# A change to a kernel

A Trainium2 kernel in raw Bass. Each change is traced through the code before it is run; then its result is given, and at the end why.

## The inputs

From the reference program:

~~~python
D_MODEL = 1024
BATCH = 1
SEQ = 1024
DEPTH = 2
N_MIXERS = 3
NORM_EPS = 1e-6
ROPE_THETA = 10000.0
RET_HEADS = 4
RET_QK_DIM = D_MODEL // RET_HEADS
RET_V_DIM = 2 * D_MODEL // RET_HEADS
RET_CHUNK = 128
LRU_WIDTH = -(-(4 * D_MODEL // 3) // 256) * 256
LRU_BLOCKS = 8
LRU_BLOCK_W = LRU_WIDTH // LRU_BLOCKS
LRU_C = 8.0
CONV_WIDTH = 4
SWA_HEAD_DIM = 64
SWA_Q_HEADS = D_MODEL // SWA_HEAD_DIM
SWA_KV_HEADS = 4
SWA_GROUP = SWA_Q_HEADS // SWA_KV_HEADS
SWA_WINDOW = 128
SWA_BLOCK = 128
FFN_HIDDEN = -(-(8 * D_MODEL // 3) // 256) * 256
N_RET = len(range(0, DEPTH, N_MIXERS))
N_LRU = len(range(1, DEPTH, N_MIXERS))
N_SWA = len(range(2, DEPTH, N_MIXERS))
kernel_name = 'hybrid_retention_rglru_swa_sink_decoder'
~~~

The reference program's inputs, by name, type and shape:

~~~text
x: float32 [1, 1024, 1024]
positions: int32 [1, 1024]
mix_norm: float32 [2, 1024]
ffn_norm: float32 [2, 1024]
final_norm: float32 [1024]
ret_w_in: float32 [1, 1024, 6144]
ret_w_out: float32 [1, 2048, 1024]
lru_w_in: float32 [1, 1024, 3072]
lru_conv_w: float32 [1, 4, 1536]
lru_conv_b: float32 [1, 1536]
lru_w_r: float32 [1, 8, 192, 192]
lru_b_r: float32 [1, 8, 192]
lru_w_i: float32 [1, 8, 192, 192]
lru_b_i: float32 [1, 8, 192]
lru_lambda: float32 [1, 1536]
lru_w_out: float32 [1, 1536, 1024]
swa_w_qkv: float32 [0, 1024, 1536]
swa_b_qkv: float32 [0, 1536]
swa_sinks: float32 [0, 16]
swa_w_out: float32 [0, 1024, 1024]
swa_b_out: float32 [0, 1024]
ffn_w_gu: float32 [2, 1024, 5632]
ffn_w_down: float32 [2, 2816, 1024]
~~~

## The kernel

This version passes the check below. Parts that the changes do not touch are left out, as marked.

~~~python
from contextlib import ExitStack
import concourse.bass as bass
from concourse import mybir
from concourse.alu_op_type import AluOpType as ALU
ACT = mybir.ActivationFunctionType
AX_X = mybir.AxisListType.X
F32 = mybir.dt.float32
F32R = mybir.dt.float32r
I32 = mybir.dt.int32
P = 128
D = 1024
S = 1024
KT = D // P
SB = S // P
BANK = 512
EPS = 1e-6
HEADS = 4
DK = D // HEADS
DV = 2 * D // HEADS
LRU = 1536
BLOCK_W = LRU // 8
GT = 3
GROUPS = LRU // (GT * P)
FFN = 2816
CT = 2
CHUNKS = FFN // (CT * P)
RING = 3
SCORES = ([(c, P * c, BANK - P * c) for c in range(4)]
          + [(c, q, 256) for c in range(4) for q in (512, 768)]
          + [(c, P * c, S - P * c) for c in range(4, 8)])
SCORE_AT = [sum(n for _, _, n in SCORES[:i]) for i in range(len(SCORES))]
SCORE_COLS = sum(n for _, _, n in SCORES)
MEETS = [(0, 1), (0, 1, 2), (1, 2)]
J_QK, J_G, J_S, J_V, J_O, J_T, J_W = 0, 8, 16, 32, 40, 48, 56
HEAD_JOBS = 72
NORM_JOBS = 16
JB_RET = NORM_JOBS
JB_RET_END = JB_RET + HEADS * HEAD_JOBS
JB_NORM = {0: 0, 2: JB_RET_END}
# ... lines 40 to 46 stand in the diff
H_OF = (H_Q11, H_T1, H_T3, H_T2, H_Q21, H_T4, H_Q22)
BANK_OF = (0, 1, 2, 3, 0, 1, 2)
PRODUCTS = 7
F_UNITS, F_MM, F_EV, F_SUMS = 2 * PRODUCTS + 4, 2 * PRODUCTS + 18, 2 * PRODUCTS + 16, 8
E_T5, E_T7, E_T6, E_G1, E_C21, E_C12, E_G2 = range(7)
UNIT_EV = tuple(range(14)) + (14, 22, 23, 31)
PLACES = [(u, p) for u in range(2) for p in range(PRODUCTS)]
PLACES_FIRST = [(0, 0), (1, 0), (0, 4), (1, 4)] + [(u, p) for u in range(2) for p in (1, 2, 3, 5, 6)]
AT = {up: i for i, up in enumerate(PLACES)}
AT_FIRST = {up: i for i, up in enumerate(PLACES_FIRST)}
FOUR = range(4)
HN_ACT = ([(w, k) for k in FOUR for w in ("Q11h", "q11")] + [(w, k) for k in FOUR for w in ("Q21h", "q21")]
          + [("q12", 0), ("q12", 1), ("T1h", 0), ("q12", 2), ("T1h", 1), ("q12", 3), ("T1h", 2), ("T1h", 3)]
          + [("Q22h", 0), ("Q22h", 1), ("T3h", 0), ("Q22h", 2), ("T3h", 1), ("Q22h", 3), ("T3h", 2), ("T3h", 3)]
          + [("T2h", k) for k in FOUR] + [("T4h", k) for k in FOUR])
HN_DVE = ([("Q11l", k) for k in FOUR] + [("Q21l", k) for k in FOUR]
          + [("T1", 0), ("T1", 1), ("T1l", 0), ("T1", 2), ("T1l", 1), ("T1", 3), ("T1l", 2), ("T1l", 3)]
          + [("T3", k) for k in FOUR] + [("T2", k) for k in FOUR] + [("Q22l", k) for k in FOUR]
          + [("T2l", 2), ("T2l", 3)]
          + [("T4", 0), ("T4", 1), ("T4l", 0), ("T4", 2), ("T4l", 1), ("T4", 3), ("T4l", 2), ("T4l", 3)])
HN_POOL = [("T3l", k) for k in FOUR] + [("T2l", 0), ("T2l", 1)]
HX_DVE, HX_ACT = 12, 4
HT_BANK = (4, 5, 6, 7, 4, 5, 6, 7, 1, 2, 3, 5, 6, 7, 2, 3)
FIRST, FIRST_LRU = (0, 2), (0, 1)
DVE_BLOCKS = 5
ACT_BLOCKS = SB - DVE_BLOCKS
C_MIX, C_FFN, C_CONV, C_CONVB, C_BR, C_BI, C_LAM = 0, 16, 32, 80, 92, 104, 116
class Tally:
    def __init__(self, sem):
        self.sem, self.base, self.n, self.turn, self.per = sem, 0, 0, None, 0
    def loop(self, turn, per):
        self.turn, self.per, self.start = turn, per, self.n
    def end(self, turns):
        assert self.n - self.start == self.per, (self.n - self.start, self.per)
        self.n = self.start + self.per * turns
        self.turn = None
    def up(self, ins):
# ... lines 84 to 88 left out
def build(nc, x, positions, mix_norm, ffn_norm, final_norm, ret_w_in, ret_w_out, lru_w_in, lru_conv_w,
# ... lines 90 to 92 left out
    with ctx:
# ... lines 94 to 97 left out
        X = sb("residual", SB * D)
# ... lines 99 to 110 left out
        fa_hi, fa_lo = over(0, "f_act_hi", CT * S, F32R), over(32, "f_act_lo", CT * S, F32R)
# ... lines 112 to 123 left out
        h_hi, h_lo = sb("h_hi", KT * S, F32R), sb("h_lo", KT * S, F32R)
        raw = sb("w_raw", RING * 512)
        w_hi, w_lo = sb("w_hi", RING * 512, F32R), sb("w_lo", RING * 512, F32R)
# ... lines 127 to 129 left out
        with ExitStack() as one:
            xn = sb("xn", SB * D, F32, one)
        a_hi, a_lo = sb("a_hi", 4096, F32R), sb("a_lo", 4096, F32R)
# ... lines 133 to 143 left out
        rope_dram = nc.dram_tensor("rope_tables", (2, P, S), F32, kind="Internal").ap()
        def bank(e, a=0, n=BANK):
            return ps[:, (e % 8) * BANK + a:(e % 8) * BANK + a + n]
# ... lines 147 to 149 left out
        def f_unit(j, last=False):
# ... lines 151 to 155 left out
            c = slice(j % RING * 512, (j % RING + 1) * 512)
            return f_hi[:, c], f_lo[:, c]
        def out_unit(j, extra):
            ring = RING if extra is ro else 2
            if j < ring:
                c = slice(j * 512, (j + 1) * 512)
                return w_hi[:, c], w_lo[:, c]
# ... lines 163 to 175 left out
        def by_halves(n, nh, s):
            return (JB_RET_END if n == 1 else JB_LRU_END) - 16 + s // 4 * 8 + nh * 4 + s % 4
        def hn_at(order, what, k, layer):
            return layer * len(order) + order.index((what, k)) + 1
        def h_cut(form, k):
            return slice(form * 2048 + k * 512, form * 2048 + (k + 1) * 512)
        def t_cut(k):
            return slice(k * 512, (k + 1) * 512)
# ... lines 184 to 190 left out
        def norm_turns(n):
            if n == 0 or n % 2:
                return [(0, 4, (1, 3, 0, 6)[n]), (4, SB, (2, 4, 0, 7)[n])]
            return [(0, SB, 5)] if n < 4 else [(s, s + 1, 8 + s) for s in range(SB)]
# ... lines 195 to 198 left out
        spare = [xn[:, c:c + 512] for c in (GT * S, GT * S + 512, 4096 + GT * S)]
# ... lines 200 to 202 left out
        x_in = [sem(f"x_in{i}") for i in range(SB)]
        vec_in, pos_in, fn_in = sem("vec_in"), sem("pos_in"), sem("fn_in")
        raw_in = [sem(f"raw_in{i}") for i in range(RING)]
        w_rounded, w_ready, w_begun = sem("w_rounded"), sem("w_ready"), sem("w_begun")
        ident_ready, vec_T, cols_ready = sem("ident_ready"), sem("vec_T"), sem("cols_ready")
        psum_full, psum_free = sem("psum_full"), sem("psum_free")
# ... lines 209 to 233 left out
        l_scan, y_out, y_rounded, y_ready = (
            sem("l_scan"), sem("y_out"), sem("y_rounded"), sem("y_ready"))
# ... lines 236 to 238 left out
        def _(sp):
            for s in range(SB):
# ... lines 241 to 250 left out
            sp.dma_start(pos[:], positions.to_broadcast([P, S])).then_inc(pos_in, 16)
            sp.dma_start(invf[:], inv_freq).then_inc(pos_in, 16)
            def load(slot, src, ready):
                if ready is not None:
                    sp.wait_ge(w_ready, ready)
# ... lines 256 to 314 left out
            sp.wait_ge(psum_full, JB_RET + (HEADS - 1) * HEAD_JOBS + J_O)
            ffn(0)
            def gates(g, w, n, behind=None):
# ... lines 318 to 324 left out
                for dst, src in pieces:
                    if behind is not None and dst is pieces[-1][0]:
                        sp.wait_ge(w_ready, behind)
                    sp.dma_start(dst, src).then_inc(wri_in, 16)
            def into(g, gate, u0, waited=False, restart=False):
                for j in range(6):
                    tile, kh = j // 2, j % 2
                    src = rows(lru_w_in[0], kh, (0 if gate else LRU) + g * (GT * P) + tile * P)
                    load(j % RING, src, None if waited and j == 0 else last(u0 + j, j, restart))
            def outof(g, u0):
                for j in range(6):
                    nh, k = j // 3, j % 3
                    src = lru_w_out[0][bass.ds(g * (GT * P) + k * P, P), nh * 512:(nh + 1) * 512]
                    load(j % RING, src, last(u0 + j, j, False))
# ... lines 339 to 343 left out
            with sp.Fori(1, GROUPS) as g:
                u0 = UB_LRU + g * 18 - 6
                into(g, False, u0)
                gates(g, lru_w_r, 2 * g, last(u0 + 6, 0, False))
                into(g, True, u0 + 6, waited=True)
                gates(g, lru_w_i, 2 * g + 1)
                outof(g - 1, u0 + 12)
            outof(GROUPS - 1, UB_LRU + GROUPS * 18 - 6)
            sp.wait_ge(psum_full, JB_LRU + L_FIRST + (GROUPS - 2) * L_TURN + L_OUT)
            ffn(1)
            sp.wait_ge(f_mm, chunk_no(1, CHUNKS - 1) * F_MM + AT[1, 0] + 1)
            sp.dma_start(fn[:], final_norm.rearrange("(a n) -> a n", a=1).to_broadcast([P, D]))\
              .then_inc(fn_in, 16)
            for s in range(SB):
                sp.wait_ge(out_ready, s + 1)
                sp.dma_start(out[0, s * P:(s + 1) * P, :], X[:, s * D:(s + 1) * D]).then_inc(out_done, 16)
            sp.wait_ge(out_done, 16 * SB)
        @block.gpsimd
        def _(pool):
            nc.gpsimd.memset(ident[:], 0.0).then_inc(ident_ready, 1)
            pool.wait_ge(ident_ready, 1)
            nc.gpsimd.affine_select(out=ident[:], in_=ident[:], compare_op=ALU.not_equal, fill=1.0, base=0,
                                    pattern=[[-1, P]], channel_multiplier=1).then_inc(ident_ready, 1)
            def touch(col):
                nc.gpsimd.tensor_tensor(small[:, 62:63], col, col, ALU.subtract)
            def split(slot, loads, u, used, place=None):
                cut = slice(slot * 512, (slot + 1) * 512)
                hi, lo = (w_hi[:, cut], w_lo[:, cut]) if place is None else place
                pool.wait_ge(raw_in[slot], loads)
                if used is not None:
                    pool.wait_ge(w_begun, used)
                touch(raw[:, slot * 512:slot * 512 + 1])
                nc.gpsimd.tensor_copy(hi, raw[:, cut]).then_inc(w_rounded, 1)
                pool.wait_ge(w_rounded, u + 1)
                nc.gpsimd.tensor_tensor(lo, raw[:, cut], hi.bitcast(F32), ALU.subtract).then_inc(w_ready, 1)
            def head(h, first, last=False):
                for j in range(HEAD_UNITS):
                    u, slot, place = h * HEAD_UNITS + j, j % RING, None
                    used = None if first and j < RING else u if j < 2 else u - 1
                    if last and j >= HEAD_UNITS - 8 + RING:
                        pool.wait_ge(psum_full, JB_RET + h * HEAD_JOBS + J_T)
                        used, place = None, out_unit(j - (HEAD_UNITS - 8), ro)
                    split(slot, 16 * (h * (11 if slot < 2 else 10) + j // RING + 1), u, used, place)
            head(0, True)
            with pool.Fori(1, HEADS - 1) as h:
                head(h, False)
            head(HEADS - 1, False, True)
            landed = [HEADS * (11 if slot < 2 else 10) for slot in range(RING)]
            def units(n, u0, before, restart=False, last=False):
# ... lines 393 to 399 stand in the diff
                hi, lo = f_unit(j, last)
                pool.wait_ge(f_whi, units + j + 1)
                nc.gpsimd.tensor_tensor(lo, src, hi.bitcast(F32), ALU.subtract).then_inc(f_wready, 1)
            def f_add(out, one, other, op):
                nc.gpsimd.tensor_tensor(out, one, other, op).then_inc(f_summed, 1)
            def tile_units(n, u):
                units, sums, j = n * F_UNITS, n * F_SUMS + 4 * u, PRODUCTS * u
                p11, p21, p22, p12 = (f_in_raw(4 * u + i) for i in range(4))
                one, two = f_in_sum(0), f_in_sum(1)
                landed = 16 * ((2 * n + 1) if u == 0 else n + 1)
                pool.wait_ge(f_in[4 * u + 1], landed)
                pool.wait_ge(f_in[4 * u + 2], landed)
                pool.wait_ge(f_wready, units + j - (0 if j else 4))
                f_add(one, p21, p22, ALU.add)
                f_lo_of(units, j, p11)
                pool.wait_ge(f_summed, sums + 1)
                f_add(p21, p11, p21, ALU.subtract)
                f_lo_of(units, j + 1, one)
                pool.wait_ge(f_wready, units + j + 1)
                f_add(two, one, p11, ALU.subtract)
                f_lo_of(units, j + 2, p21)
                pool.wait_ge(f_in[4 * u + 3], landed)
                pool.wait_ge(f_summed, sums + 3)
                pool.wait_ge(f_wready, units + j + 2)
                f_add(one, two, p12, ALU.subtract)
                f_lo_of(units, j + 3, two)
                pool.wait_ge(f_summed, sums + 4)
                f_lo_of(units, j + 4, p12)
                f_lo_of(units, j + 5, p22)
                f_lo_of(units, j + 6, one)
            def first_units(layer):
                n = chunk_no(layer, 0)
                units, sums = n * F_UNITS, n * F_SUMS
                raws = [[f_in_raw(4 * u + i) for i in range(4)] for u in range(2)]
                one, two = f_in_sum(0), f_in_sum(1)
                def landed(u, i):
                    pool.wait_ge(f_in[4 * u + i], 16 * ((2 * n + 1) if u == 0 else n + 1))
# ... lines 437 to 444 left out
                def sum_1(u):
                    landed(u, 1)
                    landed(u, 2)
                    f_add(one, raws[u][1], raws[u][2], ALU.add)
# ... lines 449 to 511 left out
            def gates(g, n, at):
                pool.wait_ge(wri_in, 64 * (n + 1))
                touch(wri_raw[:, 0:1])
                cut = slice(at * 1152, (at + 1) * 1152)
# ... lines 516 to 523 left out
            with pool.Fori(1, GROUPS) as g:
                u0 = UB_LRU + g * 18 - 6
                now = [n + g * 6 - 2 for n in landed]
                units(6, u0, now)
                pool.wait_ge(psum_full, JB_LRU + L_FIRST + (g - 1) * L_TURN + 1)
                gates(g, 2 * g, 0)
                units(6, u0 + 6, [n + 2 for n in now])
                gates(g, 2 * g + 1, 1)
                units(6, u0 + 12, [n + 4 for n in now])
            units(6, UB_LRU + GROUPS * 18 - 6, [n + GROUPS * 6 - 2 for n in landed], last=True)
            ffn(1)
        @block.tensor
        def _(pe):
            def free(e):
                pe.wait_ge(psum_free, e - 7)
            def three(o, l_hi, l_lo, r_hi, r_lo, start, stop, begins=False, onto=False):
                m = nc.tensor.matmul(o, l_hi, r_hi, start=start, stop=False, skip_group_check=onto)
                if begins:
                    m.then_inc(w_begun, 1)
                nc.tensor.matmul(o, l_hi, r_lo, start=False, stop=False, skip_group_check=onto)
                return nc.tensor.matmul(o, l_lo, r_hi, start=False, stop=stop, skip_group_check=onto)
            def rows_unit(j, u, kh, banks):
                pe.wait_ge(w_ready, u + 1)
                for kk in range(4):
                    w = slice((j % RING) * 512 + kk * P, (j % RING) * 512 + (kk + 1) * P)
                    for hf in range(2):
                        r = slice((kh * 4 + kk) * S + hf * 512, (kh * 4 + kk) * S + (hf + 1) * 512)
                        m = three(bank(banks[hf]), w_hi[:, w], w_lo[:, w], h_hi[:, r], h_lo[:, r],
                                  kh == 0 and kk == 0, kh == 1 and kk == 3, kk == 0 and hf == 0)
                        if kh == 1 and kk == 3:
                            m.then_inc(psum_full, 1)
            def cols_unit(j, u, k, nk, l_hi, l_lo, at, e0, base, ready=None):
                pe.wait_ge(w_ready, u + 1)
                w = slice((j % RING) * 512, (j % RING + 1) * 512)
                for s in range(SB):
                    if k == 0:
                        free(base + e0 + s)
# ... lines 561 to 563 left out
                    m = three(bank(e0 + s), l_hi[:, c:c + P], l_lo[:, c:c + P], w_hi[:, w], w_lo[:, w],
                              k == 0, k == nk - 1, s == 0)
                    if k == nk - 1:
                        m.then_inc(psum_full, 1)
            def tile_rows(j, u, base, banks, wait):
                free(base + wait)
                rows_unit(j, u, 0, banks)
                rows_unit(j + 1, u + 1, 1, banks)
            def out_by_halves(n, extra, nk, u0, l_hi, l_lo, ready, meanwhile):
                for half in range(2):
                    for nh in range(2):
                        for k in range(nk):
                            j = nh * nk + k
                            if half == 0:
                                pe.wait_ge(w_ready, u0 + j + 1)
# ... lines 579 to 581 left out
                            for i in range(4):
# ... lines 583 to 587 left out
                                c = k * S + (half * 4 + i) * P
                                m = three(bank(b), l_hi[:, c:c + P], l_lo[:, c:c + P], w_h, w_l,
                                          k == 0, k == nk - 1, half == 0 and i == 0)
                                if k == nk - 1:
                                    m.then_inc(psum_full, 1)
                            if half:
                                meanwhile(nh, k)
            def norm_and_tile(n, u0, banks):
                e0 = JB_NORM[n]
                def transposes(k):
                    for hf in range(2):
# ... lines 599 to 614 left out
                        m.then_inc(psum_full, 1)
                def products(k):
                    pe.wait_ge(psum_free, e0 + 2 * k + 2)
                    if k % 4 == 0:
                        pe.wait_ge(w_ready, u0 + k // 4 + 1)
                    w = slice(k * P, (k + 1) * P)
                    for hf in range(2):
                        r = slice(k * S + hf * 512, k * S + (hf + 1) * 512)
                        m = three(bank(banks[hf]), w_hi[:, w], w_lo[:, w], h_hi[:, r], h_lo[:, r],
                                  k == 0, k == KT - 1, k % 4 == 0 and hf == 0)
                        if k == KT - 1:
                            m.then_inc(psum_full, 1)
# ... lines 627 to 635 left out
            def head(h, first, last=False):
# ... lines 637 to 643 left out
                for k in range(KT):
                    cols_unit(8 + k, ub + 8 + k, k, KT, h_hi, h_lo, k * S, J_G, base)
                for i, (c, q, n) in enumerate(SCORES):
                    if i == 0:
                        pe.wait_ge(qk_ready, h * 8 + 8)
                    free(base + J_S + i)
                    for d in range(2):
                        kc, qc = (2 + d) * S + c * P, d * S + q
                        m = three(bank(J_S + i, 0, n), a_hi[:, kc:kc + P], a_lo[:, kc:kc + P],
                                  a_hi[:, qc:qc + n], a_lo[:, qc:qc + n], d == 0, d == 1)
                    m.then_inc(psum_full, 1)
                for k in range(KT):
                    cols_unit(16 + k, ub + 16 + k, k, KT, h_hi, h_lo, k * S, J_V, base)
                pe.wait_ge(s_ready, h * 16 + 16)
                for s in range(SB):
                    free(base + J_O + s)
                    pe.wait_ge(psum_free, base + J_V + s + 1)
                    for c in range(s + 1):
                        i = next(i for i, (cc, q, n) in enumerate(SCORES) if cc == c and q <= s * P < q + n)
                        a = SCORE_AT[i] + s * P - SCORES[i][1]
                        m = three(bank(J_O + s), b_hi[:, a:a + P], b_lo[:, a:a + P],
                                  a_hi[:, c * 512:(c + 1) * 512], a_lo[:, c * 512:(c + 1) * 512],
                                  c == 0, c == s)
                    m.then_inc(psum_full, 1)
                for s in range(SB):
                    free(base + J_T + s)
                    pe.wait_ge(o_ready, h * 8 + s + 1)
                    for d in range(4):
                        m = nc.tensor.transpose(bank(J_T + s, d * P, P),
                                                R3[:, s * 512 + d * P:s * 512 + (d + 1) * P], ident[:])
                    m.then_inc(psum_full, 1)
# ... lines 675 to 680 left out
                for nh in range(2):
                    for k in range(4):
                        j = 24 + nh * 4 + k
                        cols_unit(j, ub + j, k, 4, b_hi, b_lo, k * S, J_W + nh * 8, base,
# ... lines 685 to 727 left out
            def product(n, u, p, at=AT):
# ... lines 729 to 731 left out
                for k in range(4):
                    w, r = slice(k * P, (k + 1) * P), h_cut(form, k)
                    m = three(f_bank(u, p), w_h[:, w], w_l[:, w], H_hi[:, r], H_lo[:, r],
# ... lines 735 to 779 left out
            def ffn(layer):
                def tile(n, u):
                    for p in range(PRODUCTS):
                        if p < 4:
                            pe.wait_ge(f_ev, n * F_EV - SB + 4 * u + p + 1)
                        again(n, u, p)
                        product(n, u, p)
                def down(n, nh, k, s, w, fresh):
                    if k == 0:
                        pe.wait_ge(f_ev, fresh)
                    at = k * S + s * P
                    b = (s if w is None else 2 * s + nh) % 8
                    w_h, w_l = f_unit(2 * PRODUCTS + 2 * nh + k, w is not None)
                    return three(ps[:, b * BANK:(b + 1) * BANK], fa_hi[:, at:at + P], fa_lo[:, at:at + P],
# ... lines 794 to 800 left out
                def chunk(c, first=False, last=False):
# ... lines 802 to 808 left out
                    if last:
# ... lines 810 to 818 left out
                        for s in range(4, SB):
# ... lines 820 to 825 left out
                    for nh in range(2):
                        for k in range(CT):
                            pe.wait_ge(f_wready, n * F_UNITS + 2 * PRODUCTS + 2 * nh + k + 1)
                            for s in range(SB):
# ... lines 830 to 832 left out
                                if k or s == SB - 1:
# ... lines 834 to 840 left out
            def lru_into(u0, base, e0, first=False):
                for tile in range(GT):
                    e = e0 + 2 * tile
                    if first and tile == 0:
                        norm_and_tile(2, u0, FIRST_LRU)
                    else:
                        tile_rows(2 * tile, u0 + 2 * tile, base, (e, e + 1), e + 1)
            def lru_gates(g, base, e0, u_hi, u_lo):
                pe.wait_ge(wri_ready, 2 * g + 2)
                for hf in range(2):
                    for tile in range(GT):
                        for m_i in range(2):
                            e = e0 + (hf * GT + tile) * 2 + m_i
                            free(base + e)
                            if hf == 0 and m_i == 0 and tile < 2:
                                pe.wait_ge(u_ready, 3 * g + 2 + tile)
                            for kt in MEETS[tile]:
                                w = slice(m_i * 1152 + kt * 384 + tile * P, m_i * 1152 + kt * 384 + (tile + 1) * P)
                                r = slice(kt * S + hf * 512, kt * S + (hf + 1) * 512)
                                m = three(bank(e), wri_hi[:, w], wri_lo[:, w], u_hi[:, r], u_lo[:, r],
                                          kt == MEETS[tile][0], kt == MEETS[tile][-1])
                            m.then_inc(psum_full, 1)
            def lru_outof(g, u0, base, e0, nh, y_hi, y_lo):
                for k in range(GT):
                    j = nh * 3 + k
                    if nh == 0:
                        pe.wait_ge(y_ready, g * 6 + k + 4)
                    cols_unit(j, u0 + j, k, GT, y_hi, y_lo, k * S, e0, base)
            lru_into(UB_LRU, JB_LRU, 0, True)
            lru_into(UB_LRU + 6, JB_LRU, 6)
            lru_gates(0, JB_LRU, 12, a_hi, a_lo)
            with pe.Fori(1, GROUPS - 1) as g:
                base, u0 = JB_LRU + L_FIRST + (g - 1) * L_TURN, UB_LRU + g * 18 - 6
                lru_into(u0, base, 0)
                lru_into(u0 + 6, base, 6)
                for nh in range(2):
                    lru_outof(g - 1, u0 + 12, base, L_OUT + 8 * nh, nh, a_hi, a_lo)
                lru_gates(g, base, L_RI, a_hi, a_lo)
# ... lines 879 to 887 stand in the diff
            ffn(1)
        @block.scalar
        def _(act):
            def full(e):
                act.wait_ge(psum_full, e + 1)
            def square_rows(s, half, into=None):
                c = s * D + half * 512
                into = r3(s) if into is None else into
                nc.scalar.activation(into, X[:, c:c + 512], ACT.Square,
                                     accum_out=ssq[:, half * 8 + s:half * 8 + s + 1]).then_inc(n_sq, 1)
            def load_sqrt():
                nc.scalar.activation(small[:, 71:72], ident[:, 0:1], ACT.Sqrt)
            def stats(n):
                if n:
                    load_sqrt()
                    for s in range(SB):
                        added(act, n, 0, s)
                        square_rows(s, 0)
                for first, end, turn in norm_turns(n):
                    for s in range(first, end):
                        if n == 0:
                            act.wait_ge(x_in[s], 16)
                            square_rows(s, 0)
                        else:
                            added(act, n, 1, s)
                            act.wait_ge(n_sq, 16 * n - 8 + s + 1)
                            square_rows(s, 1)
                    act.wait_ge(n_var, turn)
                    nc.scalar.activation(rstd[:, first:end], ssq[:, first:end],
                                         ACT.Sqrt, bias=eps, scale=1.0 / D).then_inc(n_root, 1)
            def norm(n):
                stats(n)
                def scaled(half):
                    for s in range(DVE_BLOCKS, SB):
                        c = s * D + half * 512
                        nc.scalar.activation(xn[:, c:c + 512], X[:, c:c + 512], ACT.Copy,
                                             scale=rstd[:, s:s + 1]).then_inc(xn_act, 1)
# ... lines 925 to 928 left out
                for k in range(KT):
                    for hf in range(2):
# ... lines 931 to 933 left out
                        nc.scalar.activation(h_hi[:, k * S + hf * 512:k * S + (hf + 1) * 512], nbank(n, i),
# ... lines 935 to 938 left out
            for i in range(2):
# ... lines 940 to 942 left out
                nc.scalar.activation(R3[:, (1 - i) * S:(2 - i) * S], scr[:, (2 + i) * S:(3 + i) * S],
                                     ACT.Sin).then_inc(rope_in, 16)
                act.wait_ge(rope_in, 16 * (i + 1))
                act.dma_start(rope_dram[i], R3[:, (1 - i) * S:(2 - i) * S]).then_inc(rope_saved, 16)
            def head(h, first):
                base = JB_RET + h * HEAD_JOBS
                if not first:
                    act.wait_ge(psum_full, base)
                    act.dma_start(R3[:, 0:S], rope_dram[1]).then_inc(rope_in, 16)
                    act.dma_start(R3[:, S:2 * S], rope_dram[0]).then_inc(rope_in, 16)
                act.dma_start(dk[:], decay[bass.ds(h, 1)].rearrange("a p n -> (a p) n")).then_inc(decay_in, 16)
                for i in range(8):
                    pair, hf, d = i // 4, (i // 2) % 2, i % 2
                    act.wait_ge(rope_out, h * 8 + i + 1)
                    c = (2 * pair + d) * S + hf * 512
                    nc.scalar.activation(a_hi[:, c:c + 512], (t(0), t(1), t(2), r3(7))[i % 4], ACT.Copy)\
                        .then_inc(qk_rounded, 1)
                for s in range(SB):
# ... lines 961 to 965 left out
                    nc.scalar.activation(t(s % 3), bank(J_G + s), ACT.Sigmoid).then_inc(g_sig, 1)
# ... lines 967 to 970 left out
                for s in range(SB):
                    full(base + J_V + s)
                    nc.scalar.activation(a_hi[:, s * 512:(s + 1) * 512], bank(J_V + s), ACT.Copy)\
# ... lines 974 to 976 left out
                for s in range(SB):
# ... lines 978 to 980 left out
                    nc.scalar.activation(t(s % 3), bank(J_O + s), ACT.Square,
# ... lines 982 to 986 left out
                for s in range(SB):
                    full(base + J_T + s)
                    nc.scalar.activation(b_hi[:, 0:4096].rearrange("p (d n) -> p d n", d=4)[:, :, s * P:(s + 1) * P],
                                         bank(J_T + s).rearrange("p (d n) -> p d n", d=4), ACT.Copy)\
# ... lines 991 to 1024 left out
            def act_round(n, u, half):
                act.wait_ge(f_act, 4 * n + 2 * u + half + 1)
                at = u * S + half * 512
# ... lines 1028 to 1032 left out
            def ffn_norm(layer):
# ... lines 1034 to 1062 left out
                for s in range(4, SB):
# ... lines 1064 to 1070 left out
                for s in range(4, SB):
                    added(act, n, 1, s)
                    square_rows(s, 1, r3(s - 4))
                root(n, 4, SB, turn_b)
# ... lines 1075 to 1164 left out
            def gelu(g, base, e0):
                for tile in range(GT):
                    full(base + e0 + 2 * tile + 1)
                    act.wait_ge(y_ready, g * 6)
                    b = (e0 + 2 * tile) % 8 * BANK
                    nc.scalar.activation(R3[:, tile * S:(tile + 1) * S], ps[:, b:b + 2 * BANK],
                                         ACT.Gelu_apprx_tanh).then_inc(gelu_done, 1)
            def u_round(g, base, u_hi, begun=None, full_to=None):
                for tile in range(GT):
                    if begun is not None and tile < 2:
                        act.wait_ge(w_begun, begun + tile)
                    elif full_to is not None:
                        act.wait_ge(psum_full, full_to)
                    act.wait_ge(psum_free, base + 2 * tile + 2)
                    nc.scalar.activation(u_hi[:, tile * S:(tile + 1) * S], uc[:, tile * S:(tile + 1) * S],
                                         ACT.Copy).then_inc(u_rounded, 1)
            def gate_chain(g, base, e0, y_hi):
                def gates(i):
                    tile = i % GT
# ... lines 1184 to 1186 left out
                    nc.scalar.activation(r_buf[i % 4], bank(e0 + 2 * i), ACT.Sigmoid,
# ... lines 1188 to 1191 left out
                    nc.scalar.activation(i_buf[i % 3], bank(e0 + 2 * i + 1), ACT.Sigmoid,
                                         bias=gc_gate[:, 18 + tile:19 + tile]).then_inc(i_sig, 1)
                def tanh_exp(items):
                    for i in items:
# ... lines 1196 to 1198 left out
                        nc.scalar.activation(s_buf[i % 2], r_buf[i % 4], ACT.Tanh,
                                             scale=gc_gate[:, 21 + i % GT:22 + i % GT]).then_inc(r_tanh, 1)
                    for i in items:
                        act.wait_ge(r_tanh, 6 * g + i + 1)
                        nc.scalar.activation(r_buf[i % 4], r_buf[i % 4], ACT.Exp,
                                             scale=gc_gate[:, i % GT:i % GT + 1]).then_inc(a_exp, 1)
# ... lines 1205 to 1207 left out
                def y_round(items):
                    for i in items:
                        act.wait_ge(y_out, 6 * g + i + 1)
                        act.wait_ge(psum_full, base + e0 + (6 if i < GT else 12))
                        at = i % GT * S + i // GT * 512
# ... lines 1213 to 1230 left out
            u_round(0, JB_LRU, a_hi)
            gelu(0, JB_LRU, 6)
            gate_chain(0, JB_LRU, 12, a_hi)
            with act.Fori(1, GROUPS - 1) as g:
                base = JB_LRU + L_FIRST + (g - 1) * L_TURN
                gelu(g, base, 6)
                u_round(g, base, a_hi, UB_LRU + g * 18 - 6 + 12 + GT + 2, base + L_RI)
                gate_chain(g, base, L_RI, a_hi)
            base = JB_LRU + L_FIRST + (GROUPS - 2) * L_TURN
            gelu(GROUPS - 1, base, 6)
            u_round(GROUPS - 1, base, h_hi, None, base + L_OUT)
            gate_chain(GROUPS - 1, base, L_RI_LAST, h_hi)
# ... lines 1243 to 1255 left out
        def _(dve):
# ... lines 1257 to 1260 left out
            def full(e):
                dve.wait_ge(psum_full, e + 1)
            TT, TS, STT = nc.vector.tensor_tensor, nc.vector.tensor_scalar, nc.vector.scalar_tensor_tensor
            def inverse_root(n, first, end, turn):
# ... lines 1265 to 1272 left out
                TT(ssq[:, first:end], ssq[:, first:end], ssq[:, 8 + first:8 + end], ALU.add).then_inc(n_var, 1)
# ... lines 1274 to 1276 left out
            def norm(n):
# ... lines 1278 to 1288 left out
                for k in range(KT):
                    for hf in range(2):
                        i = 2 * k + hf
                        g = (C_MIX + (n // 2) * 8 if n % 2 == 0 else C_FFN + (n // 2) * 8) + k
                        c = slice(k * S + hf * 512, k * S + (hf + 1) * 512)
                        dve.wait_ge(h_rounded, 8 * n + i + 1)
                        STT(h_lo[:, c], nbank(n, i), cols[:, g:g + 1], h_hi[:, c].bitcast(F32),
# ... lines 1296 to 1301 left out
            ang, tmp, rs, rc = (scr[:, i * S:(i + 1) * S] for i in (6, 7, 2, 3))
# ... lines 1303 to 1305 left out
            for unit in (4096.0, 1.0):
# ... lines 1307 to 1309 left out
                for part in parts:
                    link(STT(ang, tmp, -part * unit, ang, ALU.mult, ALU.add))
# ... lines 1312 to 1314 left out
            TS(rc, rc, -1.0, 1.5707963267948966, ALU.mult, ALU.add).then_inc(table_arg, 1)
            def add(e, le, s, nh):
                c = slice(s * D + nh * 512, s * D + (nh + 1) * 512)
                full(e)
                TT(X[:, c], bank(le), X[:, c], ALU.add).then_inc(psum_free, 1)
            def head(h, last=False):
                base = JB_RET + h * HEAD_JOBS
                dve.wait_ge(rope_in, h * 32 + 32)
                for pair in range(2):
                    n, e, b = h * 8 + pair * 4, base + 4 * pair, 4 * pair
                    cs, sn = (R3[:, 0:512], R3[:, 512:1024]), (R3[:, S:S + 512], R3[:, S + 512:S + 1024])
                    ac, as_, bs, bc = (t(0), t(2)), (t(1), r3(7)), (r3(4), r3(6)), (r3(5), r3(4))
                    dve.wait_ge(psum_full, e + 2)
                    TT(ac[0], bank(b), cs[0], ALU.mult)
                    TT(as_[0], bank(b), sn[0], ALU.mult).then_inc(psum_free, 1)
                    TT(ac[1], bank(b + 2), cs[1], ALU.mult)
                    TT(as_[1], bank(b + 2), sn[1], ALU.mult)
                    dve.wait_ge(psum_full, e + 4)
                    TT(bs[0], bank(b + 1), sn[0], ALU.mult)
                    TT(bc[0], bank(b + 1), cs[0], ALU.mult).then_inc(psum_free, 1)
                    TT(bs[1], bank(b + 3), sn[1], ALU.mult).then_inc(psum_free, 1)
# ... lines 1336 to 1338 left out
                    TT(bc[1], bank(b + 3), cs[1], ALU.mult).then_inc(psum_free, 1)
                    TT(as_[0], bc[0], as_[0], ALU.add).then_inc(rope_out, 1)
                    TT(ac[1], ac[1], bs[1], ALU.subtract).then_inc(rope_out, 1)
                    dve.wait_ge(psum_free, e + 4)
                    TT(as_[1], bc[1], as_[1], ALU.add).then_inc(rope_out, 1)
                    for i in range(4):
                        hf, d = i // 2, i % 2
                        c = slice((2 * pair + d) * S + hf * 512, (2 * pair + d) * S + (hf + 1) * 512)
                        dve.wait_ge(qk_rounded, n + i + 1)
                        TT(a_lo[:, c], (as_ if d else ac)[hf], a_hi[:, c].bitcast(F32), ALU.subtract)\
# ... lines 1349 to 1351 left out
                for s in range(SB):
                    dve.wait_ge(g_sig, h * 8 + s + 1)
                    i = TT(r3(s), bank(J_G + s), t(s % 3), ALU.mult)
                    i.then_inc(psum_free, 1)
                dve.wait_ge(decay_in, h * 16 + 16)
                for i in range(len(SCORES) + 1):
                    if i < len(SCORES):
# ... lines 1359 to 1364 left out
                        dst, src, m = T[:, (i % 3) * 512:(i % 3) * 512 + n], bank(J_S + i, 0, n), q // P - c
# ... lines 1366 to 1375 left out
                for s in range(SB):
                    dve.wait_ge(v_rounded, h * 8 + s + 1)
                    c = slice(s * 512, (s + 1) * 512)
                    i = TT(a_lo[:, c], bank(J_V + s), a_hi[:, c].bitcast(F32), ALU.subtract)
                    i.then_inc(psum_free, 1)
                def gate_o(blocks):
                    for s in blocks:
                        dve.wait_ge(o_sq, h * 8 + s + 1)
                        TT(r3(s), bank(J_O + s), r3(s), ALU.mult).then_inc(psum_free, 1)
                def mean(hf):
                    q = slice(hf * 4, hf * 4 + 4)
                    TS(ssq[:, q], ssq[:, q], 1.0 / DV, EPS, ALU.mult, ALU.add).then_inc(o_var, 1)
                def norm_o(hf):
                    q = slice(hf * 4, hf * 4 + 4)
# ... lines 1390 to 1401 left out
                for s in range(SB):
                    dve.wait_ge(ot_rounded, h * 8 + s + 1)
                    cut = (slice(None), slice(None), slice(s * P, (s + 1) * P))
                    i = TT(b_lo[:, 0:4096].rearrange("p (d n) -> p d n", d=4)[cut],
                           bank(J_T + s).rearrange("p (d n) -> p d n", d=4),
# ... lines 1407 to 1410 left out
                for nh in range(2):
                    for s in range(SB):
                        add(base + J_W + nh * 8 + s, J_W + nh * 8 + s, s, nh)
# ... lines 1414 to 1418 left out
            def norm_by_halves(layer):
# ... lines 1420 to 1424 left out
                def adds(half, nh):
                    for i in range(4):
                        e = by_halves(n, nh, half * 4 + i)
                        add(e, i + (4 * nh if half == 0 else 0), half * 4 + i, nh)
# ... lines 1429 to 1465 left out
                inverse_root(n, 4, SB, turn_b)
# ... lines 1467 to 1494 left out
            def ffn(layer):
                def tile(n, u, at):
# ... lines 1497 to 1501 left out
                    for e, p in ((E_T5, 1), (E_T7, 2), (E_T6, 3)):
# ... lines 1503 to 1505 left out
                        TT(t, f_bank(u, p), t, ALU.add).then_inc(f_ev, 1)
# ... lines 1507 to 1521 left out
                def lower(n, u, half):
                    at = u * S + half * 512
# ... lines 1524 to 1526 left out
                def chunk(c, at=AT, last=False, between=lambda: None):
# ... lines 1528 to 1533 left out
                    for nh in range(2):
                        for s in range(SB):
# ... lines 1536 to 1544 left out
            def f_add(b, nh, s):
                c = slice(s * D + nh * 512, s * D + (nh + 1) * 512)
                TT(X[:, c], ps[:, b * BANK:(b + 1) * BANK], X[:, c], ALU.add).then_inc(f_ev, 1)
# ... lines 1548 to 1551 left out
            def lam_log():
# ... lines 1553 to 1556 left out
                link(TS(z, small[:, 12:24], 2.0, None, ALU.add))
# ... lines 1558 to 1560 left out
                link(TS(acc, zz, 1.0 / 17, 1.0 / 15, ALU.mult, ALU.add))
                for n in (13, 11, 9, 7, 5, 3, 1):
                    link(TT(acc, acc, zz, ALU.mult))
                    link(TS(acc, acc, 1.0 / n, None, ALU.add))
                link(TT(acc, acc, z, ALU.mult))
                link(STT(acc, acc, 2.0, small[:, 24:36], ALU.mult, ALU.add))
# ... lines 1567 to 1571 left out
            def take(dst, g):
                return nc.vector.tensor_copy(dst[:].rearrange("p (q c) -> p q c", q=8),
                                             group_cols[:, :, bass.ds(GT * g, GT)])
            def conv(g, base, e0):
                link(take(gc_conv, g))
                for tile in range(GT):
                    full(base + e0 + 2 * tile + 1)
                    b = (e0 + 2 * tile) % 8 * BANK
                    u = uc[:, tile * S:(tile + 1) * S]
                    def w(j):
                        return gc_conv[:, 3 * j + tile:3 * j + tile + 1]
                    link(TS(u, ps[:, b:b + S], w(3), w(4), ALU.mult, ALU.add))
                    for back in (1, 2, 3):
                        i = STT(u[:, back:], ps[:, b:b + S - back], w(3 - back), u[:, back:], ALU.mult, ALU.add)
# ... lines 1586 to 1588 left out
            def gelu_seen(g, e0):
                for tile in range(GT):
                    dve.wait_ge(gelu_done, 3 * g + tile + 1)
                    nc.vector.memset(small[:, 64 + tile:65 + tile], 0.0).then_inc(psum_free, 2)
            def u_split(g, u_hi, u_lo, tiles=range(GT)):
                for tile in tiles:
                    c = slice(tile * S, (tile + 1) * S)
                    dve.wait_ge(u_rounded, 3 * g + tile + 1)
                    TT(u_lo[:, c], uc[:, c], u_hi[:, c].bitcast(F32), ALU.subtract).then_inc(u_ready, 1)
            def gate_chain(g, y_hi, y_lo, meanwhile=lambda nh: None):
                def cut(i):
                    return slice(i % GT * S + i // GT * 512, i % GT * S + i // GT * 512 + 512)
# ... lines 1601 to 1604 left out
                def scans(items):
                    first = step.now()
                    for j, i in enumerate(items):
                        dve.wait_ge(a_exp, 6 * g + i + 1)
                        dve.wait_ge(t_root, 6 * g + i + 1)
                        step.up(STT(s_buf[i % 2], r_buf[i % 4], 1.0, s_buf[i % 2], ALU.add, ALU.mult))
# ... lines 1611 to 1613 left out
                    for j, i in enumerate(items):
                        dve.wait_ge(dve_step, first + j + 3)
                        tile, hf = i % GT, i // GT
                        start = uc[:, tile * S + 511:tile * S + 512] if hf else 0.0
                        k = nc.vector.tensor_tensor_scan(uc[:, cut(i)], r_buf[i % 4], uc[:, cut(i)], start,
                                                         ALU.mult, ALU.add)
# ... lines 1620 to 1623 left out
                def y_split(items):
                    for i in items:
                        dve.wait_ge(y_rounded, 6 * g + i + 1)
                        TT(y_lo[:, cut(i)], R3[:, cut(i)], y_hi[:, cut(i)].bitcast(F32), ALU.subtract)\
                            .then_inc(y_ready, 1)
                link(take(gc_gate, g))
                TS(gc_gate[:, 0:3], gc_gate[:, 21:24], -2.0, None, ALU.mult).then_inc(gc_ready, 1)
                gated((0, 1))
                scans((0, 1))
                gated((2, 3))
                y_split((0, 1))
                gated((4, 5))
                scans((2, 3))
                y_split((2, 3))
                meanwhile(0)
                scans((4, 5))
                y_split((4, 5))
                meanwhile(1)
            per_turn = 1 + 3 * 3 + 1 + 6 * 2
            conv(0, JB_LRU, 0)
            u_split(0, a_hi, a_lo)
            gelu_seen(0, 6)
            gate_chain(0, a_hi, a_lo)
            with dve.Fori(1, GROUPS - 1) as g:
                base = JB_LRU + L_FIRST + (g - 1) * L_TURN
                step.n -= per_turn
                step.loop(g, per_turn)
                conv(g, base, 0)
                gelu_seen(g, 6)
                for s in range(SB):
                    add(base + L_OUT + s, L_OUT + s, s, 0)
                u_split(g, a_hi, a_lo, (0, 1))
                for s in range(SB):
                    add(base + L_OUT + 8 + s, L_OUT + 8 + s, s, 1)
                u_split(g, a_hi, a_lo, (2,))
                gate_chain(g, a_hi, a_lo)
            step.end(GROUPS - 1)
            base = JB_LRU + L_FIRST + (GROUPS - 2) * L_TURN
# ... lines 1662 to 1670 stand in the diff
            def final(s):
                turn = norm_turns(4)[s][2]
                dve.wait_ge(n_root, turn)
                nc.vector.reciprocal(rstd[:, s:s + 1], rstd[:, s:s + 1]).then_inc(n_rstd, 1)
                dve.wait_ge(n_rstd, turn)
                STT(X[:, s * D:(s + 1) * D], X[:, s * D:(s + 1) * D], rstd[:, s:s + 1], fn[:],
                    ALU.mult, ALU.mult).then_inc(out_ready, 1)
            dve.wait_ge(fn_in, 16)
            for s in range(SB):
                for nh in range(2):
                    dve.wait_ge(f_mm, chunk_no(1, CHUNKS - 1) * F_MM + 2 * PRODUCTS + 2 * s + nh + 1)
                    f_add((2 * s + nh) % 8, nh, s)
                if s:
                    final(s - 1)
            final(SB - 1)
INS = ["x", "positions", "mix_norm", "ffn_norm", "final_norm", "ret_w_in", "ret_w_out", "lru_w_in",
       "lru_conv_w", "lru_conv_b", "lru_w_r", "lru_b_r", "lru_w_i", "lru_b_i", "lru_lambda", "lru_w_out",
       "ffn_w_gu", "ffn_w_down"]
def constants():
    import numpy as np
    freq = np.float32(10000.0) ** (-np.arange(P, dtype=np.float32) * np.float32(2.0) / np.float32(DK))
    log_gamma = np.log1p(-(2.0 ** (-5.0 - np.arange(HEADS, dtype=np.float64))))
    rel = np.arange(BANK, dtype=np.float64)[None, :] - np.arange(P, dtype=np.float64)[:, None]
    table = np.where(rel >= 0, np.exp(np.maximum(rel, 0.0) * log_gamma[:, None, None]), 0.0) * DK ** -0.5
    blocks = np.exp(P * np.arange(8)[None, None, :] * log_gamma[:, None, None]) * np.ones((1, P, 1))
    table = np.concatenate([table, blocks], axis=2)
    return {"inv_freq": freq.reshape(P, 1).astype(np.float32), "decay": table.astype(np.float32)}
def kernel(**inputs):
    import numpy as np
    import concourse.bacc as bacc
    from concourse.bass_utils import run_bass_kernel_spmd
    nc = bacc.Bacc("TRN2", target_bir_lowering=False, num_devices=1, dynamic_dma_scratch_size=4096)
    arrays, args = {}, []
    given = {name: np.ascontiguousarray(inputs[name]) for name in INS}
    for name, a in {**given, **constants()}.items():
        arrays[f"in_{name}"] = a
        args.append(nc.dram_tensor(f"in_{name}", a.shape, mybir.dt.from_np(a.dtype), kind="ExternalInput").ap())
    y = nc.dram_tensor("out_y", (1, S, D), F32, kind="ExternalOutput").ap()
# ... lines 1709 to 1711 left out
~~~

## The check

Each version is built for the chip and then run in the instruction-level simulator with its race detector on. The run must end, and the outputs must be finite and agree with the reference within bounds. A version can fail by a data race, a semaphore race, a deadlock, NaN or inf, wrong values, a read of memory that it has not written, or a refusal by the build. The simulator fills memory that was never written with NaN and refuses most reads of bytes that still belong to an earlier tile.

## Change 1, to the kernel above

~~~diff
--- before.py
+++ after.py
@@ -40,7 +40,7 @@
 JB_LRU = JB_NORM[2] + NORM_JOBS
 L_FIRST, L_TURN, L_LAST = 24, 40, 16
 JB_LRU_END = JB_LRU + L_FIRST + (GROUPS - 1) * L_TURN + L_LAST
-L_OUT, L_RI, L_RI_LAST, L_OUT_LAST = 12, 28, 12, 24
+L_OUT, L_RI, L_RI_LAST, L_OUT_LAST = 12, 28, 16, 28
 HEAD_UNITS = 32
 UB_LRU = HEADS * HEAD_UNITS
 H_Q11, H_T1, H_T3, H_T2, H_Q22, H_T4, H_Q21 = range(7)
@@ -393,7 +393,7 @@
                 for j in range(n):
                     used, place = u0 + j - (0 if restart and j < 2 else 1), None
                     if last and j >= 2:
-                        pool.wait_ge(psum_full, JB_LRU_END - 32)
+                        pool.wait_ge(psum_full, JB_LRU_END - 28)
                         used, place = None, out_unit(j, lo)
                     split(j % RING, 16 * (before[j % RING] + j // RING + 1), u0 + j, used, place)
             def f_lo_of(units, j, src, last=False):
@@ -879,9 +879,24 @@
             base, u0 = JB_LRU + L_FIRST + (GROUPS - 2) * L_TURN, UB_LRU + (GROUPS - 1) * 18 - 6
             lru_into(u0, base, 0)
             lru_into(u0 + 6, base, 6)
-            lru_gates(GROUPS - 1, base, L_RI_LAST, h_hi, h_lo)
-            for nh in range(2):
-                lru_outof(GROUPS - 2, u0 + 12, base, L_OUT_LAST + 8 * nh, nh, a_hi, a_lo)
+            for first in (0, 4):
+                for k in range(GT):
+                    if first == 0:
+                        pe.wait_ge(y_ready, (GROUPS - 2) * 6 + k + 4)
+                        pe.wait_ge(w_ready, u0 + 12 + k + 1)
+                    w = slice(k * 512, (k + 1) * 512)
+                    for s in range(first, first + 4):
+                        e = (L_OUT if first == 0 else L_OUT_LAST - 4) + s
+                        if k == 0:
+                            free(base + e)
+                        c = k * S + s * P
+                        m = three(bank(e), a_hi[:, c:c + P], a_lo[:, c:c + P], w_hi[:, w], w_lo[:, w],
+                                  k == 0, k == GT - 1, s == (4 if k else 0))
+                        if k == GT - 1:
+                            m.then_inc(psum_full, 1)
+                if first == 0:
+                    lru_gates(GROUPS - 1, base, L_RI_LAST, h_hi, h_lo)
+            lru_outof(GROUPS - 2, u0 + 12, base, L_OUT_LAST + 4, 1, a_hi, a_lo)
             def y_there(half, k):
                 pe.wait_ge(y_ready, (GROUPS - 1) * 6 + half * GT + k + 1)
             out_by_halves(3, lo, GT, u0 + 18, h_hi, h_lo, y_there, lambda nh, k: early_transposes(1, nh, k, GT))
@@ -1662,9 +1677,12 @@
             conv(GROUPS - 1, base, 0)
             gelu_seen(GROUPS - 1, 6)
             u_split(GROUPS - 1, h_hi, h_lo)
+            for s in range(4):
+                add(base + L_OUT + s, L_OUT + s, s, 0)
             def group_before_out(nh):
-                for s in range(SB):
-                    add(base + L_OUT_LAST + 8 * nh + s, L_OUT_LAST + 8 * nh + s, s, nh)
+                for s in range(0 if nh else 4, SB):
+                    e = L_OUT_LAST - 4 + 8 * nh + s
+                    add(base + e, e, s, nh)
             gate_chain(GROUPS - 1, h_hi, h_lo, group_before_out)
             norm_by_halves(1)
             ffn(1)
~~~

### Trace

1. Hunks in order.
 - Constants: `L_RI_LAST` goes 12 to 16 and `L_OUT_LAST` 24 to 28. These are event offsets, and through `e % 8` also PSUM banks.
 - Pool, `units(..., last=True)`: the `psum_full` threshold moves from `JB_LRU_END - 32` to `JB_LRU_END - 28`.
 - PE, last group: group 2's output product for nh=0 is split into s 0..3 before the gates and s 4..7 after them. nh=1 stays in `lru_outof`. It touches `a_hi`/`a_lo`, weight slots 0..2, `w_ready`, `w_begun`, `y_ready`, `psum_free` and `psum_full`.
 - DVE, last group: four adds move ahead of `gate_chain`, and `group_before_out` is renumbered.

2. Event numbers. GROUPS = 1536/384 = 4 and JB_LRU = 16+288+16 = 320. The last turn has base = 320+24+80 = 424, and JB_LRU_END = 320+24+120+16 = 480 = base+56. PE order relative to base:
 - `lru_into` gives 0..5 and 6..11.
 - First pass, `L_OUT + s`, gives 12..15.
 - Gates, `16 + (hf*3+tile)*2 + m_i`, give 16..27.
 - Second pass, `L_OUT_LAST - 4 + s` = 24+s for s 4..7, gives 28..31.
 - `lru_outof` with e0 = 32 gives 32..39.
 That is forty consecutive events, so the half products still begin at base+40. Base 424 is a multiple of 8, so relative offsets name the same banks as absolute ones.

3. Does DVE consume under the same numbers? The early adds use `base + L_OUT + s` = 12..15 with nh 0. `group_before_out(0)` has s 4..7 and e = 24+s = 28..31. `group_before_out(1)` has e = 28-4+8+s = 32..39. Each (s, nh) pair occurs once with the event PE used for it. No block is added twice or lost.

4. ACT takes gates through `bank(e0 + 2 * i)` and `bank(e0 + 2 * i + 1)` with e0 = `L_RI_LAST` = 16, i = hf*3+tile, matching PE. `y_round` overwrites `h_hi`, which the gate matmuls read as u. It waits for `base + e0 + (6 if i < GT else 12)` = base+22 or base+28, exactly the counts after the hf=0 gates (16..21) and all gates (16..27). Both thresholds moved with the constant.

5. Pool threshold. The old base+24 was the end of gates 12..23. The new value is 480-28 = 452 = base+28, the end of gates 16..27. The `lo` place itself is on left-out lines, but the condition "all gates done" is retained, and more output work now precedes it. An unmoved 32 would have admitted the split four gate events early.

6. Weight slots: can a slot be refilled between the two passes? Units u0+12, +13, +14 sit in slots 0, 1, 2 (`split(j % RING, ...)`, PE `slice(k * 512, ...)`). The pool fills unit u after `w_begun >= u - 1`. Increments come at `s == (4 if k else 0)`:
 - k=0 at s=0 in the first pass brings the count to u0+13.
 - k=1 at s=4 in the second pass brings u0+14.
 - k=2 at s=4 brings u0+15.
 Unit u0+15 rewrites slot 0 and needs u0+14. That arrives with the completion of k=1's first second-pass matmul, after all of k=0's s 4..7. The Trainium skill's TensorE page states that matmuls start and complete in program order, so slot 0 is idle by then. Unit u0+16 (slot 1) needs u0+15, after k=1 is finished. Unit u0+17 (slot 2) needs u0+16, given by `lru_outof`'s first matmul, after k=2. Had k=1 signalled in the first pass, slot 0 would have been overwritten; it does not.

7. Does the delayed signal starve the first pass? k=1 needs `w_ready` u0+14, whose split waits for `w_begun >= u0+12`, given by the second `lru_into`. k=2 needs unit u0+14, whose split waits for u0+13, signalled by k=0 at s=0, before PE reaches k=2. The gates need `wri_ready` 8, and the pool runs `gates(g, 2 * g + 1, 1)` before `units(6, u0 + 12, ...)`. Neither forms a cycle. SP's printed `load` gates on `w_ready`, not `w_begun`.

8. y of group 2. The first pass waits for `y_ready` at 12+k+4 = 16, 17, 18, covering both halves of tile k. DVE raises these in `gate_chain(2)`, inside its loop, before anything for group 3. The second pass and nh=1 follow on the same queue. `u_round` and `gate_chain` of group 3 use `h_hi`, so `a_hi` is not the target of those writes.

9. PSUM reuse. `free(e)` asks that event e-8 be released.
 - e=12..15 (banks 4..7) need base+5..8: conv's six and `gelu_seen`'s first pair. Conv's release lines are left out.
 - e=16 (bank 0) needs base+9, which `gelu_seen`'s second pair gives.
 - e=20..23 need base+13..16, the new early adds.
 - e=24..27 need 17..20, the first gate pairs.
 - e=28..31 need gates 20..23; e=32..35 need gates 24..27; e=36..39 need adds 28..31.
 Four accumulations of the first pass lie in four different banks, each with its own start and stop, and close before the gates reuse them. The start flag clears only its own bank, so interleaving over k is sound.

10. Could releases arrive out of event order? DVE's sequence is conv, `gelu_seen`, adds 12..15, `gate_chain`, with `meanwhile(0)` after `gated((4, 5))`. Where the gate releases stand is left out. If they are with `gated`, they follow 12..15 and precede 28..31.

11. Deadlock between DVE and PE. The early adds stand after `u_split`, which needs `u_rounded`. ACT's `u_round` waits for base+12 (all `lru_into`) and for conv's releases, none depending on the first pass. `y_split((0, 1))` needs base+22: event 21 needs release 13, already done by an early add. `y_split((2, 3))` needs base+28: event 27 needs base+20, gates up to 19, released by the first two items. Adds 28..31 then need gates up to 23. The chain progresses.

12. X. The early adds touch X blocks last written by the adds of loop turn 2. `full(e)` waits on PE work that itself waited for `psum_free >= base+5`, which counts those adds. The residual's read-after-write is therefore ordered. `step` is untouched, since `add` makes no `link`.

13. Hardware rules: the new matmuls use the same float32r slices and widths (128 by 512, one bank) as `cols_unit`. No memory is added.

14. Weighing: every offset, threshold and consumer moved together. The riskiest new access is the second pass rereading slots 0..2 after the gates; `s == (4 if k else 0)` closes it by holding back the signal. What remains open is on unprinted lines, the release lines among them. The forecast is that the version will pass.

Verdict before the run: it passes the check (chance of passing: 90 in 100).

### Result

The version passed the check. It also gave the right result on a Trainium2 chip.

## Why change 1 passed

A near version deadlocked:

~~~text
DeadlockException: Deadlock detected!
simulate(): machine quiescent with 37 timeline(s) still parked — deadlock:
  core 0 I-11463: parked on SemWait { wait: SyncWait { sync_type: semaphore, id: 181, ant_name: Some("gc_ready"), wait_mode: sem_ge_imm, wait_value: Some(4), wait_reg: None }, receive_overhead_ns: 4 }
  core 0 I-13722: parked on SemWait { wait: SyncWait { sync_type: semaphore, id: 120, ant_name: Some("psum_full"), wait_mode: sem_ge_imm, wait_value: Some(437), wait_reg: None }, receive_overhead_ns: 7 }
[cut]
~~~

From that version to this one:

~~~diff
--- before.py
+++ after.py
@@ -892,5 +892,5 @@
                         c = k * S + s * P
                         m = three(bank(e), a_hi[:, c:c + P], a_lo[:, c:c + P], w_hi[:, w], w_lo[:, w],
-                                  k == 0, k == GT - 1, s == 4)
+                                  k == 0, k == GT - 1, s == (4 if k else 0))
                         if k == GT - 1:
                             m.then_inc(psum_full, 1)
~~~

The split product is easiest to break at its `w_begun` signals, because the pool splits unit u only after `w_begun >= u - 1`. In the first pass, k=2 waits for unit u0+14, whose split needs `w_begun >= u0+13`. The second `lru_into` leaves the count at u0+12, so k=0 must signal within the first pass. `s == (4 if k else 0)` does that at s=0. For k=1 and k=2 it holds the signal until s=4 of the second pass, so slots 0 to 2 are not refilled between the passes.

The near version had `s == 4` for every k. The first pass covers s 0..3, so it raised nothing: the pool waited for u0+13 and PE for the unit behind it. Event base+12 = 436 closes only at `k == GT - 1`. The parked wait for `psum_full` 437 is likely DVE's first early add, `full(base + L_OUT)`. The wait for `gc_ready` 4 is likely ACT in the last group's gate chain, since DVE raises it in `gate_chain`, after those adds.

The rule is in the code: a signal that releases a later wait of the same queue must be issued before that wait.

The trace in hindsight. The forecast was right. Step 7 decided it: k=2 "waits for u0+13, signalled by k=0 at s=0" is the link that the near version lacked. Step 6 closed the opposite danger, an early refill, for k=1 and k=2. Recounted: base 424, threshold 452 = base+28, `y_ready` 16 to 18, and slot signals u0+13, u0+14 and u0+15 agree with the code.

Step 14 named the slot reread as the riskiest access, while the near run broke at the signal coming too late; the same line governs both. Steps 5, 9 and 10 rested partly on left-out lines, for the `lo` place and for the conv and gate releases. The pass settles those doubts for the checker, and the chip run gave the right result.

To carry over. When a loop that signals buffer use is split into two passes, check for each buffer both that the signal which admits its refill comes after its last read, and that no wait earlier on the same queue depends on that signal.
